# A change to a kernel

A Trainium2 kernel in Tile. Each change is traced through the code before it is run; then its result is given, and at the end why.

## The inputs

From the reference program:

~~~python
D_MODEL = 1024
BATCH = 1
SEQ = 512
DEPTH = 2
ROPE_THETA = 10000.0
QBLOCK = 128
NORM_EPS = 1e-6
NEG_INF = -1e30
MLA_HEADS = 8
MLA_Q_LORA = 384
MLA_KV_LORA = 256
MLA_NOPE = 64
MLA_ROPE = 32
MLA_V = 64
SWA_HEADS = 8
SWA_KV_HEADS = 2
SWA_HD = 64
SWA_WINDOW = 128
DIFF_HEADS = 4
DIFF_HD = 64
FOX_HEADS = 8
FOX_HD = 64
FORGET_BIAS_MEAN = 3.0
EVEN_WIDTH = MLA_HEADS * MLA_V + SWA_HEADS * SWA_HD
ODD_WIDTH = DIFF_HEADS * 2 * DIFF_HD + FOX_HEADS * FOX_HD
EVEN_SPLITS = [MLA_Q_LORA, MLA_KV_LORA, MLA_ROPE, SWA_HEADS * SWA_HD,
               SWA_KV_HEADS * SWA_HD, SWA_KV_HEADS * SWA_HD, EVEN_WIDTH]
ODD_SPLITS = [DIFF_HEADS * 2 * DIFF_HD, DIFF_HEADS * 2 * DIFF_HD, DIFF_HEADS * 2 * DIFF_HD,
              FOX_HEADS * FOX_HD, FOX_HEADS * FOX_HD, FOX_HEADS * FOX_HD, FOX_HEADS, ODD_WIDTH]
EVEN_IN = sum(EVEN_SPLITS)
ODD_IN = sum(ODD_SPLITS)
DEPTH_2 = 1
HEAD_DIM = D_MODEL // 16
NSA_HEADS = 6
NSA_KV_GROUPS = 2
CMP_BLOCK = 32
CMP_STRIDE = 16
def setup_inputs(seed=0):
    out = dict(first_inputs(seed))
    for name, value in second_inputs(seed + 1).items():
        if name != "x":
            out[name + "_2"] = value
    return out
def setup_inputs(seed=0):
    import zlib
    import numpy as np
    out = dict(_drawn_inputs(seed))
    spreads = {}
    factors = {'b_ada': 2.783,
     'g_pre': 4.689,
     'g_post': 5.957,
     'ev_q_norm': 8.0,
     'ev_kv_norm': 8.0,
     'ev_sinks': 8.0,
     'od_subln': 8.0,
     'cmp_pos_2': 8.0,
     'w_ck1_2': 4.346,
     'w_ck2_2': 4.326,
     'hg_norm_w_2': 5.814,
     'rel_bias_2': 4.435}
    for name, (base, spread) in spreads.items():
        noise = np.random.default_rng([zlib.crc32(name.encode()), seed]).standard_normal(out[name].shape)
        drawn = base * np.exp(spread * noise) if base else spread * noise
        out[name] = jnp.asarray(drawn.astype(out[name].dtype))
    for name, factor in factors.items():
        out[name] = (out[name] * factor).astype(out[name].dtype)
    return out
~~~

## The kernel

This version passes the check below. Parts that the changes do not touch are left out, as marked.

~~~python
import math
from collections import deque
from contextlib import ExitStack
import numpy as np
import concourse.bass as bass
from concourse import mybir
F32 = mybir.dt.float32
F32R = mybir.dt.float32r
AF = mybir.ActivationFunctionType
ALU = mybir.AluOpType
AX = mybir.AxisListType
PSUM = bass.MemoryType.PSUM
T = 512
D = 1024
NEG = -1e30
class Kern:
    def __init__(self, ctx, tc, I, O):
        self.tc, self.nc, self.I, self.O = tc, tc.nc, I, O
        self.sb = ctx.enter_context(tc.tile_pool(name="sb", bufs=1))
        self.ps = ctx.enter_context(tc.tile_pool(name="ps", bufs=1, space=PSUM))
# ... lines 21 to 24 left out
        self.fq = deque()
        self.rr = {}
# ... lines 27 to 37 stand in the diff
    def t(self, shape, tag, bufs=1, dt=F32):
        bufs = self.BUFS.get(tag, bufs)
        tag, bufs = self.ring(tag, bufs)
        self.n += 1
        return self.sb.tile(shape, dt, tag=tag, bufs=bufs, name=f"{tag}_{self.n}")
# ... lines 43 to 48 left out
    def p(self, tag, shape=(128, 512)):
        self.n += 1
        tag, bufs = self.ring(tag, self.PB[tag])
        return self.ps.tile(list(shape), F32, tag=tag, bufs=bufs, name=f"{tag}_{self.n}")
    def dram(self, shape):
        self.n += 1
        return self.dr.tile(shape, F32, tag=f"d{self.n}", name=f"d{self.n}")
    def load(self, name, shape, tag, bufs=1):
# ... lines 57 to 59 left out
    def mm(self, out, a, b, start, stop):
        self.nc.tensor.matmul(out, a, b, start=start, stop=stop, skip_group_check=True)
    def mm3(self, out, a, b, start, stop):
        (ah, al), (bh, bl) = a, b
        self.mm(out, ah, bh, start, False)
        self.mm(out, ah, bl, False, False)
        self.mm(out, al, bh, False, stop)
    def split(self, hi, lo, src, eng="act"):
        if eng == "act":
            self.nc.scalar.copy(hi, src)
        else:
            self.nc.vector.tensor_copy(hi, src)
        self.nc.vector.tensor_tensor(lo, src, hi.bitcast(F32), ALU.subtract)
    def wload(self, src, tag=None):
        n = src.shape[1]
# ... lines 75 to 81 stand in the diff
        with self.tc.high_priority(offset=self.WP):
            self.nc.sync.dma_start(raw[:, :n], src)
            if self.wm[0] == "act":
                self.nc.scalar.copy(hi[:, :n], raw[:, :n])
            else:
                self.nc.gpsimd.tensor_copy(hi[:, :n], raw[:, :n])
            eng = self.nc.gpsimd if self.wm[1] == "pool" else self.nc.vector
            eng.tensor_tensor(lo[:, :n], raw[:, :n], hi[:, :n].bitcast(F32), ALU.subtract)
        return hi, lo
    def rstd(self, ss, inv_n, eps, k=1):
        nc = self.nc
        m = self.t([128, 8], "st_m", 4)[:, :k]
        r = self.t([128, 8], "st_r", 6)[:, :k]
        u = self.t([128, 8], "st_u", 4)[:, :k]
        nc.vector.tensor_scalar(m, ss, inv_n, eps, ALU.mult, ALU.add)
        nc.scalar.activation(u, m, AF.Ln)
        nc.scalar.activation(r, u, AF.Exp, scale=-0.5)
        if k == 1:
            nc.vector.scalar_tensor_tensor(u, r, m, r, ALU.mult, ALU.mult)
        else:
            nc.vector.tensor_tensor(u, r, r, ALU.mult)
            nc.vector.tensor_tensor(u, u, m, ALU.mult)
        nc.vector.tensor_scalar(u, u, -0.5, 1.5, ALU.mult, ALU.add)
        nc.vector.tensor_tensor(r, r, u, ALU.mult)
        return r
    def sumsq(self, src, n):
        ss = self.t([128, 1], "ss", 6)
        j = self.t([128, 1024], "tmp", dt=mybir.dt.bfloat16)
        self.nc.scalar.activation(j[:, :n], src, AF.Square, accum_out=ss)
        return ss
    def tr(self, out, in_):
        k = in_.shape[0]
# ... lines 114 to 120 stand in the diff
        nc.vector.reciprocal(b, b)
        nc.vector.tensor_scalar(out, y, 0.0, None, ALU.min)
        nc.scalar.activation(out, out, AF.Exp)
        nc.vector.tensor_tensor(out, out, b, ALU.mult)
    def wada(self, layer, k, c0):
        raw = self.t([128, 1024], "wraw")
        self.nc.sync.dma_start(raw, self.I["w_ada"][layer, k * 128:(k + 1) * 128, c0:c0 + 1024])
        return raw
    def gemv_acc(self, acc, raw, k):
        c = self.cond[:, k:k + 1]
        if k == 0:
            self.nc.vector.tensor_scalar(acc, raw, c, None, ALU.mult)
        else:
            self.nc.vector.scalar_tensor_tensor(acc, raw, c, acc, ALU.mult, ALU.add)
    def gemv_cols(self, acc, bias, n=8):
        ps = self.p("o")
        out = self.t([128, 8], "modc", 6)
        for j in range(8):
            self.mm(ps[:, j:j + 1], acc[:, j * 128:(j + 1) * 128], self.ones[:, 0:1], j == 0, j == 7)
            if j % n == n - 1:
                self.nc.vector.tensor_tensor(out[:, j + 1 - n:j + 1], ps[:, j + 1 - n:j + 1], bias[:, j + 1 - n:j + 1], ALU.add)
        return out
    def gemv_steps(self, layer, parts, done):
        for part in parts:
            acc = self.t([128, 1024], "sa")
            for k in range(8):
                self.gemv_acc(acc, self.wada(layer, k, part * 1024), k)
                yield
            done(part, acc)
    def bg(self, n=1):
        for _ in range(n):
            next(self.back, None)
    def gate_sum(self, layer, acc):
        self.gsum = layer, acc
    def gate_row(self):
        nc = self.nc
        layer, acc = self.gsum
        rows = self.t([128, 2, 1024], "V")
        row, g = rows[:, 0], rows[:, 1]
        nc.sync.dma_start(row, self.I["b_gate"][layer:layer + 1, :].to_broadcast([128, 1024]))
        nc.sync.dma_start(g, self.I["g_post"][layer:layer + 1, :].to_broadcast([128, 1024]))
        for h in range(2):
            s = slice(h * 512, h * 512 + 512)
            ps = self.p("o")
            self.mm(ps, self.ones, acc[:, s], True, True)
            nc.vector.tensor_tensor(row[:, s], ps, row[:, s], ALU.add)
        nc.gpsimd.tensor_tensor(row, row, g, ALU.mult)
        return row
    def mod_a(self, layer, scale):
        a = self.t([128, 8], "moda", 2)
        self.nc.vector.scalar_tensor_tensor(a, scale, 1.0, self.gpre[:, layer * 8:layer * 8 + 8], ALU.add, ALU.mult)
        return a
    def hgen(self, b, xb, a=None, shift=None):
        nc = self.nc
        if a is not None:
            ss = self.sumsq(xb, 1024)
            r = self.rstd(ss, 1.0 / D, 1e-6)
            xr = self.t([128, 1024], "P")
            nc.scalar.mul(xr, xb, r)
        else:
            xr = xb
        for h in range(2):
            ps = self.p("s")
            for j in range(4):
                c = 4 * h + j
                self.tr(ps[:, j * 128:(j + 1) * 128], xr[:, c * 128:(c + 1) * 128])
            ps3 = ps.rearrange("p (j t) -> p j t", j=4)
            hh = self.HH[:, 4 * h:4 * h + 4, b * 128:(b + 1) * 128]
            hl = self.HL[:, 4 * h:4 * h + 4, b * 128:(b + 1) * 128]
            if a is not None:
                h32 = self.t([128, 4, 128], "tmp")
                for j in range(4):
                    c = 4 * h + j
                    nc.vector.tensor_scalar(h32[:, j, :], ps3[:, j, :], a[:, c:c + 1], shift[:, c:c + 1], ALU.mult, ALU.add)
                src = h32
            else:
                src = ps3
            self.split(hh, hl, src)
    def new_h(self):
        self.HH = self.t([128, 8, T], "hh", 1, F32R)
        self.HL = self.t([128, 8, T], "hl", 1, F32R)
    def zchunk(self, w, n=128):
        hi, lo = self.wload(w)
        self.bg(self.bgn)
        ps = self.p("acc")
        for k in range(8):
            s = slice(k * n, (k + 1) * n)
            self.mm3(ps[:n], (hi[:, s], lo[:, s]), (self.HH[:, k, :], self.HL[:, k, :]), k == 0, k == 7)
        return ps
    def tokgroup(self, w, n):
        kk = min(8, 1024 // n)
        ws = [self.wload(w[:, k0 * n:min(k0 + kk, 8) * n]) for k0 in range(0, 8, kk)]
        for b in range(4):
            bs = slice(b * 128, (b + 1) * 128)
# ... lines 215 to 233 left out
    def half_split(self, hi, lo, src, scale=None):
# ... lines 235 to 241 left out
    def stack_q(self, src, scale=None):
# ... lines 243 to 262 left out
    def hi_both(self, src, scale=None):
        kh, a, lo = (self.t([128, T], "qk", dt=F32R) for _ in range(3))
# ... lines 265 to 271 left out
    def softmax(self, blocks, smm, add, c, init=None):
        nc = self.nc
        tot = sum(blocks)
        P = self.t([128, 1280], "P")
# ... lines 276 to 292 left out
    def transp(self, P, offs, kbs):
        hi = self.t([128, 1664], "pth", dt=F32R)
        lo = self.t([128, 1664], "ptl", dt=F32R)
        for i in range(4):
# ... lines 297 to 302 left out
            if n == 1:
                v = lambda x: x[:, a:a + 128]
                src = ps[:, :128]
            else:
                v = lambda x: x[:, a:a + 384 * n].rearrange("p (j t) -> p j t", j=n)[:, :, :128] if a + 384 * n <= 1664 else \
                    x[:, a - 256:a - 256 + 384 * n].rearrange("p (j t) -> p j t", j=n)[:, :, 256:384]
                src = ps[:, :n * 128].rearrange("p (j t) -> p j t", j=n)
            self.split(v(hi), v(lo), src)
        return hi, lo
    def pv64(self, ps, PT, vhl, ranges, start=True, stop=True):
        hi, lo = PT
        n = len(ranges)
        for i, (kb, q0, q1) in enumerate(ranges):
# ... lines 316 to 318 left out
            self.mm(ps[0:64, q0:q1], v[:, 0:64], lo[:, s], False, stop and i == n - 1)
    def merge(self, o, ab, ps):
        nc = self.nc
        tmp = self.t([64, T], "tmp")
        nc.scalar.copy(tmp, ps[64:128])
        nc.vector.tensor_tensor(o[64 * ab:64 * ab + 64], ps[0:64], tmp, ALU.add)
    def fill(self, n=1):
        for _ in range(n):
            if self.fq:
# ... lines 328 to 339 stand in the diff
        self.credit += self.R[rate]
        while self.credit >= 1:
            self.credit -= 1
            self.fill()
# ... lines 344 to 367 left out
    def outproj(self, w, order, og, first, tags=(None,) * 4):
        wv = lambda h, fp: w[:, (h * 4 + fp) * 1024:(h * 4 + fp + 1) * 1024]
        acc = [self.p("acc" if b < self.PB["acc"] else "s") for b in range(4)]
        O = {}
        for i, fp in enumerate(order):
# ... lines 373 to 376 left out
            for b in range(4):
                bs = slice(b * 128, (b + 1) * 128)
# ... lines 379 to 385 left out
        for b in range(4):
            bs = slice(b * 128, (b + 1) * 128)
# ... lines 388 to 392 left out
            yield b, ps
    def residual(self, w, order, og, nxt):
        nc = self.nc
        grow = self.gate_row()
        yg = self.t([128, 4, 512], "V")
        s1 = [self.t([128, 1], "ss1", 4) for _ in range(4)]
        def first(b, ps):
            j = self.t([128, 1024], "tmp", dt=mybir.dt.bfloat16)
            nc.scalar.activation(j[:, :512], ps, AF.Square, accum_out=s1[b])
            nc.vector.tensor_tensor(yg[:, b, :], ps, grow[:, :512], ALU.mult)
        for b, ps in self.outproj(w, order, og, first, self.OT):
            xb = self.t([128, D], "P")
            nc.sync.dma_start(xb, self.xd[b])
            s2 = self.sumsq(ps, 512)
            y2 = self.t([128, 512], "tmp")
            nc.vector.tensor_tensor(y2, ps, grow[:, 512:], ALU.mult)
            ss = self.t([128, 1], "ss", 6)
            nc.vector.tensor_tensor(ss, s1[b], s2, ALU.add)
            r = self.rstd(ss, 1.0 / D, 1e-6)
            nc.vector.scalar_tensor_tensor(xb[:, :512], yg[:, b, :], r, xb[:, :512], ALU.mult, ALU.add)
            nc.vector.scalar_tensor_tensor(xb[:, 512:], y2, r, xb[:, 512:], ALU.mult, ALU.add)
            nxt(b, xb)
    def setup(self):
        nc = self.nc
        nc.scalar.preload_act_table_set("natural_log_exp_and_others")
        self.xd = [self.I["x"][b * 128:(b + 1) * 128, :] for b in range(4)]
        cc = self.load("c", [128, 8], "lamx")
# ... lines 420 to 430 left out
    def first_h(self):
        nc = self.nc
        acc = {}
        for part, tag in ((1, "pth"), (0, "sa")):
            acc[part] = self.t([128, 1024], tag)
            for k in range(8):
                raw = self.t([128, 1024], ("V", "og", "V", "V", "og")[(8 * part + k) % 5])
                nc.sync.dma_start(raw, self.I["w_ada"][0, k * 128:(k + 1) * 128, part * 1024:(part + 1) * 1024])
                self.gemv_acc(acc[part], raw, k)
            if part == 1:
                a = self.mod_a(0, self.gemv_cols(acc[1], self.bada[:, 8:16]))
                x0 = []
                for b in range(4):
                    xb = self.t([128, D], "P")
                    nc.sync.dma_start(xb, self.xd[b])
                    x0.append(xb)
        for xb in x0:
# ... lines 448 to 459 left out
        for c in range(8):
# ... lines 461 to 463 left out
            eng = nc.gpsimd if c % 3 == 2 else nc.vector
            eng.tensor_tensor(lo, x, hi.bitcast(F32), ALU.subtract)
    def mod_done(self, part, acc):
        self.modv[part] = self.gemv_cols(acc, self.bada[:, 16 + 8 * part:24 + 8 * part])
    def even(self):
        nc, I = self.nc, self.I
# ... lines 470 to 472 left out
        def nxt(n):
            nonlocal o
# ... lines 475 to 480 stand in the diff
        sinm = cst[:, 384:512].rearrange("p (b d) -> p b d", b=4)
        sink = self.t([128, 8], "sink")
        nc.sync.dma_start(sink, I["ev_sinks"].to_broadcast([128, 8]))
        nsink = self.t([128, 8], "nsink")
        nc.vector.tensor_scalar(nsink, sink, -1.0, None, ALU.mult)
        cs = self.load("rope64", [128, 2, T], "cs")
        self.cos, self.sin = cs[:, 0], cs[:, 1]
        self.cm = self.load("cm", [128, 512], "cm")
        o = 8 * (512 + 288)
# ... lines 490 to 495 stand in the diff
            r = self.rstd(self.sumsq(ps[:, :384], 384), 1.0 / 384, 1e-6)
            nc.vector.tensor_scalar(cqn[:, b, :], ps[:, :384], r, None, ALU.mult)
            sv = ps[:, 384:512].rearrange("p (g d) -> p g d", g=2)
            self.split(VS[:, b, :, 0, :], VS[:, b, :, 1, :], sv)
        ckn = self.t([128, 4, 288], "V")
        for b, ps in self.tokgroup(nxt(8 * 288), 288):
# ... lines 502 to 508 stand in the diff
        nc.vector.tensor_tensor(kr2[:, :, 0:16], z[:, :, 16:32], sinm[:, :, 0:16], ALU.mult)
        nc.vector.tensor_tensor(kr2[:, :, 16:32], z[:, :, 0:16], sinm[:, :, 16:32], ALU.mult)
        nc.vector.tensor_tensor(kr, kr, kr2, ALU.add)
# ... lines 512 to 523 left out
        def head(h):
            pr, ab = divmod(h, 2)
            if ab == 0:
                if pr < 3:
                    QS[pr + 1] = self.stack_q(self.rope(self.zchunk(nxt(1024))))
                ots[pr] = self.t([128, T], "tmp")
            kh, kl = KS[h // 4]
            q = QS[pr][ab]
            hs = slice(64 * ab, 64 * ab + 64)
            def smm(i, ps):
                k0 = max(i - 1, 0) * 128
                k1 = (i + 1) * 128
                qs = slice(i * 128, (i + 1) * 128)
                self.mm(ps, q[:, qs], kh[:, k0:k1], True, False)
                self.mm(ps, q[hs, qs], kl[hs, k0:k1], False, True)
            P, offs, nm, s = self.softmax(blocks, smm, lambda i: swm[:, 128:256] if i == 0 else swm, 0.125, nsink[:, h:h + 1])
            e = self.t([128, 4], "sk_e", 2)
            nc.scalar.activation(e, nm, AF.Exp, bias=sink[:, h:h + 1])
            nc.vector.tensor_tensor(s, s, e, ALU.add)
            nc.vector.reciprocal(s, s)
            self.normalise(P, offs, blocks, s)
            yield
            PT = self.transp(P, offs, kbs)
            yield
            po = self.p("o")
            self.pv64(po, PT, lambda kb: VS[:, kb, h // 4].rearrange("p a d -> p (a d)"), rng)
            self.merge(ots[pr], ab, po)
            if ab == 1:
                G2(pr, ots[pr])
        self.pipe((head(h) for h in range(8)), "swa")
# ... lines 554 to 556 left out
    def mla(self, cqn, ckn, kr, cosm, sinm, G1):
        nc, I = self.nc, self.I
# ... lines 559 to 561 left out
        for c in range(5):
            ps = self.p("acc")
            src = (lambda b: cqn[:, b, c * 128:(c + 1) * 128]) if c < 3 else (lambda b: ckn[:, b, (c - 3) * 128:(c - 2) * 128])
# ... lines 565 to 571 left out
        ps = self.p("acc")
# ... lines 573 to 576 left out
        hi, lo = self.wload(W[:, 0:768])
        QR = [(self.t([128, T], "qk", dt=F32R), self.t([128, T], "qk", dt=F32R)) for i in range(2)]
        qr = self.t([128, 4, 256], "P")
        for b in range(4):
            ps = self.p("acc")
            for k in range(3):
                s = slice(k * 256, (k + 1) * 256)
                bs = slice(b * 128, (b + 1) * 128)
# ... lines 585 to 597 left out
        hi, lo = self.wload(W[:, 768:1792])
        V = [self.t([128, 4, 4, 2, 64], "V", dt=F32R) for _ in range(2)]
# ... lines 600 to 638 left out
        qk = {0: pair_qk(0)}
        ots = {}
        def head(h):
            pr, ab = divmod(h, 2)
            if ab == 0:
                if pr < 3:
                    qk[pr + 1] = pair_qk(pr + 1)
                ots[pr] = self.t([128, T], "tmp")
            qh, ql, kh, kl = qk[pr][ab]
            def smm(i, ps):
                qs = slice(i * 128, (i + 1) * 128)
                n = (i + 1) * 128
                self.mm3(ps, (qh[:, qs], ql[:, qs]), (kh[:, :n], kl[:, :n]), True, True)
            P, offs, nm, s = self.softmax(blocks, smm, lambda i: self.cm[:, 384 - 128 * i:512], 96 ** -0.5)
            nc.vector.reciprocal(s, s)
            self.normalise(P, offs, blocks, s)
            yield
            PT = self.transp(P, offs, kbs)
            yield
            po = self.p("o")
            self.pv64(po, PT, lambda kb: V[h // 4][:, kb, h % 4].rearrange("p a d -> p (a d)"), rng)
            self.merge(ots[pr], ab, po)
            if ab == 1:
                G1(pr, ots[pr])
        self.pipe((head(h) for h in range(8)), "mla")
# ... lines 664 to 677 left out
    def rms_rows(self, ps, lhs, src, inv_n):
        nc = self.nc
        sq = self.t([128, T], "tmp")
        nc.scalar.activation(sq, src, AF.Square)
        self.mm(ps, lhs, sq, True, True)
        r = self.t([128, T], "tmp")
        nc.scalar.activation(r, ps, AF.Ln, scale=inv_n, bias=self.eps)
        nc.scalar.activation(r, r, AF.Exp, scale=-0.5)
        return r
    def odd(self, a1, sh1):
        nc, I = self.nc, self.I
        W = I["w_od"]
        off = 0
        def nxt(n):
            nonlocal off
            r = W[:, off:off + n]
            off += n
            return r
        lam_init = 0.8 - 0.6 * math.exp(-0.3)
        lp = self.t([128, 256], "tmp")
        nc.sync.dma_start(lp, I["od_lambda"].to_broadcast([128, 256]))
# ... lines 699 to 715 left out
        for i in range(2):
            n = 264 - 8 * i
            for b, ps in self.tokgroup(nxt(8 * n), n):
                v = ps[:, 0:256].rearrange("p (h d) -> p h d", h=2)
                self.split(VD[i][:, b, :, 0, :], VD[i][:, b, :, 1, :], v)
                if i == 0:
                    nc.vector.tensor_tensor(xx[:, b, :], ps[:, 256:264], fb, ALU.add)
        lf = self.t([128, 4, 8], "nsink")
        self.logsig(lf, xx, 32, (128, 4, 8))
        ps = self.p("acc")
        for b in range(4):
            self.mm(ps[0:8, b * 128:512], lf[:, b, :], ut[:, 0:512 - b * 128], b == 0, b == 3)
        FD = self.dram([2, 8, 4, 512])
        for i, sc in ((0, 8.0), (1, -8.0)):
            F = self.t([8, 2, T], "wraw", dt=F32R)
            nc.scalar.mul(F[:, 0, :], ps[0:8], sc)
            nc.vector.scalar_tensor_tensor(F[:, 1, :], ps[0:8], sc, F[:, 0, :].bitcast(F32), ALU.mult, ALU.subtract)
            nc.sync.dma_start(FD[i, :, 2 * i:2 * i + 2, :], F.bitcast(F32))
            one = self.t([8, 2, T], "wraw")
            nc.vector.memset(one, 1.0)
            nc.sync.dma_start(FD[i, :, 2 - 2 * i:4 - 2 * i, :], one)
        def proj_diff():
            q = self.stack_q(self.rope(self.zchunk(nxt(1024))))
            zk = self.rope(self.zchunk(nxt(1024)))
            ka, kb, kl = self.hi_both(zk)
            return q, (ka, kb), kl
        og0, og1 = (self.t([128, 4, T], "og") for _ in range(2))
        def attn_diff(h):
# ... lines 744 to 747 left out
            for ab in range(2):
                hs = slice(64 * ab, 64 * ab + 64)
# ... lines 750 to 754 left out
                P, offs, nm, sm = self.softmax(blocks, smm, lambda i: self.cm[:, 384 - 128 * i:512], 0.125)
# ... lines 756 to 770 left out
            po = self.p("o")
# ... lines 772 to 782 left out
        self.pipe((attn_diff(h) for h in range(4)), "diff")
# ... lines 784 to 790 left out
        def proj_fox(pr):
# ... lines 792 to 801 left out
            xb = self.t([128, T], "qk", dt=F32R)
# ... lines 803 to 809 left out
        def head(h):
            pr, ab = divmod(h, 2)
            if ab == 0 and pr < 3:
                pj[pr + 1] = proj_fox(pr + 1)
            q, q2, k, k2 = pj[pr]
            def smm(i, ps):
                qs = slice(i * 128, (i + 1) * 128)
                n = (i + 1) * 128
                self.mm(ps, q[ab][:, qs], k[ab][:, :n], True, False)
                self.mm(ps, q2[ab][:, qs], k2[ab][0:68, :n], False, True)
            P, offs, nm, sm = self.softmax(blocks, smm, lambda i: self.cm[:, 384 - 128 * i:512], 0.125)
            nc.vector.reciprocal(sm, sm)
            self.normalise(P, offs, blocks, sm)
            yield
            PT = self.transp(P, offs, kbs)
            yield
            po = self.p("o")
            self.pv64(po, PT, lambda kb: VF[h // 4][:, kb, h % 4].rearrange("p a d -> p (a d)"), rng)
            self.merge(og1[:, pr, :], ab, po)
        self.pipe((head(h) for h in range(8)), "fox")
# ... lines 830 to 832 left out
    def second(self):
        nc, I = self.nc, self.I
        W = I["w_2"]
        off = 0
        def nxt(n):
            nonlocal off
            r = W[:, off:off + n]
            off += n
            return r
        blocks, kbs, rng = self.causal()
        VG = self.t([128, 4, 384], "V")
        GZ = self.t([128, 4, 18], "tmp")
        for b, ps in self.tokgroup(W[:, 6144:6144 + 8 * 402], 402):
# ... lines 846 to 861 left out
        for b, ps in self.tokgroup(W[:, 4096:6144], 256):
# ... lines 863 to 922 left out
        w2 = self.load("w_c2", [128, 192], "wraw")
# ... lines 924 to 926 left out
        nc.vector.memset(KCL.bitcast(F32), 0.0)
        ps = self.p("acc")
# ... lines 929 to 937 stand in the diff
        for h in range(6):
            r = slice(32 * (h % 4), 32 * (h % 4) + 31)
            self.split(VC[h // 4][r, 0, :], VC[h // 4][r, 1, :], ps[0:31, 64 * (h // 3):64 * (h // 3) + 64])
        off = woff
        VN = self.t([128, 2, 4, 2, 2, 64], "V", dt=F32R)
        for b, ps in self.tokgroup(W[:, 2048:4096], 256):
            for i in range(2):
                v = ps[:, i * 128:i * 128 + 128].rearrange("p (h d) -> p h d", h=2)
                self.split(VN[:, i, b, :, 0, :], VN[:, i, b, :, 1, :], v)
# ... lines 947 to 1000 left out
        def head(h, i2):
            gg = h // 3
            if i2 == 0:
                BTs[h] = self.t([128, T], "qk")
                nc.sync.dma_start(BTs[h], bflat[h, 127:127 + 128 * 639].rearrange("(q d) -> q d", d=639)[:, 0:512])
            BT = BTs[h]
            q = Q[h // 2][h % 2]
            hs = slice(64 * (h % 2), 64 * (h % 2) + 64)
            kh, kl = KN[i2, gg]
            def smm(i, ps):
                qs = slice(i * 128, (i + 1) * 128)
                n = (i + 1) * 128
                self.mm(ps, q[:, qs], kh[:, :n], True, False)
                self.mm(ps, q[hs, qs], kl[hs, :n], False, True)
            P, offs, nm, sm = self.softmax8(blocks, smm, lambda i: BT[:, 384 - 128 * i:512])
            nc.vector.reciprocal(sm, sm)
            nc.vector.tensor_tensor(sm, sm, GS[:, :, 3 * h + 1 + i2], ALU.mult)
            self.normalise(P, offs, blocks, sm)
            yield
            PT = self.transp(P, offs, kbs)
            yield
            if i2 == 0:
                po = pos[h] = self.p("o")
                r = slice(32 * (h % 4), 32 * (h % 4) + 32)
                hi, lo = PCT[h // 4]
                v = VC[h // 4][r].rearrange("p a d -> p (a d)")
                self.mm(po, v, hi[r], True, False)
                self.mm(po[0:64], v[:, 0:64], lo[r], False, False)
            po = pos[h]
            self.pv64(po, PT, lambda kb: VN[:, i2, kb, gg].rearrange("p a d -> p (a d)"), rng, start=False, stop=i2 == 1)
            if i2 == 1:
                self.merge(og0[:, h // 2, :], h % 2, po)
        BTs = {}
        self.pipe((head(h, i2) for h in range(6) for i2 in range(2)), "nsa")
# ... lines 1035 to 1044 left out
    def stick(self, pre, VB, p, ab, ot):
        nc, I = self.nc, self.I
# ... lines 1047 to 1050 left out
        hs = slice(64 * ab, 64 * ab + 64)
# ... lines 1052 to 1072 left out
        lo = self.t([128, 1664], "ptl", dt=F32R)
# ... lines 1074 to 1088 left out
        po = self.p("o")
        self.pv64(po, (hi, lo), lambda kb: VB[:, kb, 2 * p + ab].rearrange("p a d -> p (a d)"), [(kb, kb * 128, 512) for kb in range(4)])
        self.merge(ot, ab, po)
    def hgrn(self, ws, VG, outs):
        nc, I = self.nc, self.I
# ... lines 1094 to 1108 left out
        nc.vector.tensor_scalar(alog, alog, -18.0 * math.log(10.0), None, ALU.add)
        cl = hc[:, 8:11]
        nc.vector.tensor_tensor(cl, l1m, alog, ALU.subtract)
        m1 = self.load("hmask0", [128, 4, 128], "cm")
        m2 = self.load("hmask1", [128, 1024], "cs")
# ... lines 1114 to 1120 stand in the diff
            L = self.t([128, T], "qk")
            key = self.t([128, T], "qk")
            q = self.t([128, T], "qk")
            cs = self.t([128, T], "qk")
            lf = self.t([128, T], "qk")
            self.logsig(L, pf, T, (128, T))
            nc.scalar.copy(q, pq)
            nc.vector.tensor_tensor(key, L, pf, ALU.subtract)
            nc.scalar.activation(key, key, AF.Exp, bias=l1m[:, cp])
            a = self.t([128, T], "tmp")
            nc.scalar.activation(a, L, AF.Abs, bias=cl[:, cp])
            nc.scalar.activation(a, a, AF.Exp, scale=-1.0)
            nc.scalar.activation(a, a, AF.Ln, bias=self.ones[:, 0:1])
            nc.vector.tensor_scalar(L, L, l1m[:, cp], alog[:, cp], ALU.add, ALU.max)
# ... lines 1135 to 1141 stand in the diff
            nc.gpsimd.tensor_tensor(Q8, Q8, q, ALU.mult)
            K8 = self.t([128, T], "qk")
# ... lines 1144 to 1167 stand in the diff
            lf2 = lf.rearrange("p (n t) -> p n t", t=2)[:, :, 1]
            nc.scalar.activation(E[:, 0, :], lf2, AF.Exp)
            nc.scalar.activation(E[:, 1, :], lf2, AF.Exp, scale=-1.0)
            Qb = self.t([128, 256, 2], "tmp")
            Kb = self.t([128, 256, 2], "tmp")
# ... lines 1173 to 1180 left out
            for ab in range(2):
                hs = slice(64 * ab, 64 * ab + 64)
                ps = self.p("s")
                for n in range(4):
# ... lines 1185 to 1226 stand in the diff
        lgb = self.t([128, 2, D], "V")
        lg, lb = lgb[:, 0], lgb[:, 1]
        nc.sync.dma_start(lg, I["ln_g"].to_broadcast([128, D]))
        nc.sync.dma_start(lb, I["ln_b"].to_broadcast([128, D]))
        vs = []
        def first(b, ps):
            v = self.t([128, D], "og" if b < 2 else "V")
            nc.sync.dma_start(v, self.xd[b])
            nc.vector.scalar_tensor_tensor(v[:, :512], v[:, :512], alpha, ps, ALU.mult, ALU.add)
            vs.append(v)
        for b, ps in self.outproj(w, order, og, first):
# ... lines 1238 to 1249 left out
def build(tc, I, O, stage=3):
    with ExitStack() as ctx:
        K = Kern(ctx, tc, I, O)
        nc = K.nc
        K.setup()
        K.modv = {}
        def done0(part, acc):
            K.mod_done(part, acc)
        def steps0():
            yield from K.gemv_steps(1, (0, 1), K.mod_done)
            yield from K.gemv_steps(0, (2,), lambda part, acc: K.gate_sum(0, acc))
        K.back = steps0()
        og = K.even()
        K.bg(100)
        put = lambda b, xb: nc.sync.dma_start(O["out"][b * 128:(b + 1) * 128, :], xb)
        if stage == 1:
            K.residual(I["w_out0"], [2, 3, 0, 1], og, put)
            return
        a1, sh1 = K.mod_a(1, K.modv[1]), K.modv[0]
        K.new_h()
        xd = K.dram([4, 128, D])
        def nxt(b, xb):
            nc.sync.dma_start(xd[b], xb)
            K.hgen(b, xb, a1, sh1)
        K.residual(I["w_out0"], [2, 3, 0, 1], og, nxt)
        K.xd = [xd[b] for b in range(4)]
        K.back = K.gemv_steps(1, (2,), lambda part, acc: K.gate_sum(1, acc))
        og = K.odd(a1, sh1)
        K.bg(100)
        if stage == 2:
            K.residual(I["w_out1"], [0, 1, 2, 3], og, put)
            return
        K.new_h()
        xd2 = K.dram([4, 128, D])
        def nxt2(b, xb):
            nc.sync.dma_start(xd2[b], xb)
            K.hgen(b, xb)
        K.residual(I["w_out1"], [0, 1, 2, 3], og, nxt2)
        K.xd = [xd2[b] for b in range(4)]
        tr = K.load("cst_2", [128, 512], "cst")
        K.strict = tr[:, 256:384]
        K.ones2 = tr[:, 384:512]
        K.tri = K.t([128, 128], "tri", 1, F32R)
        K.mones = K.t([128, 128], "mones", 1, F32R)
        nc.vector.tensor_copy(K.tri, tr[:, 0:128])
        nc.vector.tensor_copy(K.mones, tr[:, 128:256])
        og = K.second()
# ... lines 1297 to 1317 left out
    cm = np.zeros((128, 512), np.float32)
# ... lines 1319 to 1328 left out
    for li, w in enumerate((2, 4, 8, 16, 32, 64)):
# ... lines 1330 to 1411 left out
def kernel(**inputs):
# ... lines 1413 to 1417 left out
    arrays, I = {}, {}
    for name, a in arrs.items():
        arrays[f"in_{name}_dram"] = a
        I[name] = nc.dram_tensor(f"in_{name}_dram", a.shape, mybir.dt.from_np(a.dtype), kind="ExternalInput").ap()
    O = {"out": nc.dram_tensor("out_0_dram", (T, D), F32, kind="ExternalOutput").ap()}
# ... lines 1423 to 1426 left out
~~~

## The check

Each version is built for the chip and then run in the instruction-level simulator with its race detector on. The run must end, and the outputs must be finite and agree with the reference within bounds. A version can fail by a data race, a semaphore race, a deadlock, NaN or inf, wrong values, a read of memory that it has not written, or a refusal by the build. The simulator fills memory that was never written with NaN and refuses most reads of bytes that still belong to an earlier tile. Tile gives a tile its slot at its first write; tiles of one tag take their slots in the order in which the code first writes them, while other ready work may be reordered; a deadlock over slots is found when the kernel is built.

## Change 1, to the kernel above

~~~diff
--- before.py
+++ after.py
@@ -27,11 +27,13 @@
         self.credit = 0.0
     RR = ("wraw", "whi", "wlo", "tmp")
     WP = 200
+    WP0 = 200
     DQ = True
+    YF = ("sb",)
     BH = 1
     wm = ("act", "dve")
     WM = {}
-    R = {"swa": 1.0, "mla": 0.0, "diff": 0.5, "fox": 0.5, "hg": 0.5, "sb": 0.5, "nsa": 0.5}
+    R = {"swa": 1.0, "mla": 0.0, "diff": 0.5, "fox": 0.5, "hg": 1.0, "sb": 0.5, "nsa": 0.5}
     OT = (None, "og", "V", "og")
     PB = {"acc": 3, "s": 2, "t": 2, "o": 1}
     BUFS = {"wraw": 3, "whi": 4, "wlo": 4, "og": 2, "V": 3, "qk": 18, "tmp": 5, "P": 4, "pth": 2, "ptl": 1}
@@ -75,7 +77,7 @@
         raw = self.t([128, 1024], "wraw")
         if tag is None:
             hi = self.t([128, 1024], "whi", dt=F32R)
-            lo = self.t([128, 1024], "wlo", dt=F32R)
+            lo = raw.bitcast(F32R)
         else:
             both = self.t([128, 2, 1024], tag, dt=F32R)
             hi, lo = both[:, 0], both[:, 1]
@@ -114,7 +116,7 @@
         self.nc.tensor.transpose(out, in_, self.ident[:k, :k])
     def sigmoid(self, out, y, n):
         nc = self.nc
-        b = self.t([128, 128], "sgb", 1)[:, :n]
+        b = self.t([128, 72], "sgb", 1)[:, :n]
         nc.scalar.activation(b, y, AF.Abs)
         nc.scalar.activation(b, b, AF.Exp, scale=-1.0)
         nc.vector.tensor_scalar(b, b, 1.0, None, ALU.add)
@@ -328,12 +330,18 @@
                 self.fq.popleft()()
     def pipe(self, gens, rate):
         active = []
+        young = rate in self.YF
+        step = lambda l: [a for a in l if next(a, self) is not self]
         for g in gens:
-            active.append(g)
-            self.hook(rate)
-            active = [a for a in active if next(a, self) is not self]
+            if young:
+                new = step([g])
+                self.hook(rate)
+                active = step(active) + new
+            else:
+                self.hook(rate)
+                active = step(active + [g])
         while active:
-            active = [a for a in active if next(a, self) is not self]
+            active = step(active)
     def hook(self, rate):
         self.wm = self.WM.get(rate, ("act", "dve"))
         self.bg(self.BH)
@@ -475,6 +483,7 @@
             r = W[:, o:o + n]
             o += n
             return r
+        self.WP = self.WP0
         cst = self.load("cst_ev", [128, 512], "cst")
         swm = cst[:, 0:256]
         cosm = cst[:, 256:384].rearrange("p (b d) -> p b d", b=4)
@@ -490,6 +499,7 @@
         kz = self.rope(self.zchunk(nxt(1024)))
         qz = self.stack_q(self.rope(self.zchunk(nxt(1024))))
         oq, o = o, 0
+        self.WP = Kern.WP
         cqn = self.t([128, 4, 384], "V")
         VS = self.t([128, 4, 2, 2, 64], "V", dt=F32R)
         for b, ps in self.tokgroup(nxt(8 * 512), 512):
@@ -502,7 +512,7 @@
             r = self.rstd(self.sumsq(ps[:, :256], 256), 1.0 / 256, 1e-6)
             nc.vector.tensor_scalar(ckn[:, b, :256], ps[:, :256], r, None, ALU.mult)
             nc.scalar.copy(ckn[:, b, 256:288], ps[:, 256:288])
-        kr = self.t([128, 4, 32], "kr", 1)
+        kr = self.t([128, 4, 32], "tri", 1)
         kr2 = self.t([128, 4, 32], "tmp")
         z = ckn[:, :, 256:288]
         nc.vector.tensor_tensor(kr, z, cosm, ALU.mult)
@@ -929,9 +939,9 @@
         self.mm(ps[:, 0:62], w2[:, 0:128], hid["k"], True, True)
         kc = ps[:, 0:62].rearrange("p (g n) -> p g n", g=2)
         self.split(KCH[:, :, 0:31], KCL[:, :, 0:31], kc)
-        VC = [self.t([128, 2, 64], ("kr", "hS")[i], 1, F32R) for i in range(2)]
-        for i in range(2):
-            nc.vector.memset(VC[i].bitcast(F32), 0.0)
+        vc = self.t([128, 2, 2, 64], "hS", dt=F32R)
+        nc.vector.memset(vc.bitcast(F32), 0.0)
+        VC = [vc[:, i] for i in range(2)]
         ps = self.p("acc")
         for g in range(2):
             self.mm(ps[0:31, 64 * g:64 * g + 64], hid["v"][:, 31 * g:31 * g + 31], w2[:, 128:192], g == 0, g == 1)
@@ -1114,7 +1124,10 @@
         rst = m2[:, 512:1024]
         m2 = m2[:, 0:512].rearrange("p (a b) -> p a b", a=4)
         ones2 = self.ones2
-        for p in range(3):
+        ZZ = self.t([128, 2, 4, 2, 64], "sa")
+        nc.gpsimd.memset(ZZ, 0.0)
+        zi = [0]
+        def head(p):
             pf = self.zchunk(ws[2 * p])
             pq = self.zchunk(ws[2 * p + 1])
             cp = slice(p, p + 1)
@@ -1135,7 +1148,7 @@
             nc.vector.tensor_tensor(lf, L, a, ALU.add)
             nc.vector.tensor_tensor_scan(cs, rst, lf, 0.0, ALU.mult, ALU.add)
             c4 = cs.rearrange("p (b t) -> p b t", b=4)
-            dec = self.t([128, 4, 1], "hdec", 2)
+            dec = self.t([128, 4, 1], "hdec", 3)
             nc.scalar.activation(dec, c4[:, :, 127:128], AF.Exp)
             Q8 = self.t([128, T], "qk")
             nc.scalar.activation(Q8, cs, AF.Exp)
@@ -1144,24 +1157,27 @@
             nc.vector.tensor_tensor(K8.rearrange("p (b t) -> p b t", b=4), c4[:, :, 127:128].to_broadcast([128, 4, 128]), c4, ALU.subtract)
             nc.scalar.activation(K8, K8, AF.Exp)
             nc.gpsimd.tensor_tensor(K8, K8, key, ALU.mult)
+            yield
             pt = self.p("t")
             for n in range(3):
                 self.tr(pt[:, n * 128:(n + 1) * 128], K8[:, n * 128:(n + 1) * 128])
             KT = self.t([128, 384], "tmp")
             nc.scalar.copy(KT, pt[:, 0:384])
-            S = self.t([128, 3, 64], "hS", 1)
+            S = self.t([128, 3, 128], "hS")
+            nc.gpsimd.memset(S, 0.0)
             for n in range(3):
                 pu = self.p("t")
                 self.mm(pu[:, 0:128], KT[:, n * 128:(n + 1) * 128], VG[:, n, 128 * p:128 * p + 128], True, True)
                 for ab in range(2):
                     hs = slice(64 * ab, 64 * ab + 64)
-                    u = pu[hs, 64 * ab:64 * ab + 64]
+                    es = slice(64 * ab, 64 * ab + 64)
+                    u = pu[hs, es]
                     if n == 0:
-                        nc.vector.tensor_copy(S[hs, 0, :], u)
+                        nc.vector.tensor_copy(S[hs, 0, es], u)
                     else:
-                        nc.vector.scalar_tensor_tensor(S[hs, n, :], S[hs, n - 1, :], dec[hs, n], u, ALU.mult, ALU.add)
-            self.hook("hg")
-            A = [self.t([128, 4, 128], "qk") for _ in range(2)]
+                        nc.vector.scalar_tensor_tensor(S[hs, n, es], S[hs, n - 1, es], dec[hs, n], u, ALU.mult, ALU.add)
+            A2 = self.t([128, 2, 4, 128], "wraw")
+            A = [A2[:, ab] for ab in range(2)]
             mk = lambda i: (m1, m2)[i // 4][:, i % 4, :]
             mb = lambda i: (m1, m2)[i // 4][:, i % 4:i % 4 + 1, :].to_broadcast([128, 4, 128])
             E = self.t([128, 2, 256], "tmp")
@@ -1185,42 +1201,62 @@
                     bs = slice(n * 128, (n + 1) * 128)
                     self.mm(ps[:, bs], Kf[hs, bs], Qf[hs, bs], n == 0, n == 3)
                 nc.vector.tensor_tensor(A[ab], ps.rearrange("p (b t) -> p b t", b=4), mb(0), ALU.mult)
-            for li, wd in enumerate((2, 4, 8, 16, 32, 64)):
+            half = lambda x, wd: x.rearrange("p (n h t) -> p n h t", h=2, t=wd)[:, :, 1, :]
+            def factors(wd):
                 v = lambda x: x.rearrange("p (n h t) -> p n h t", h=2, t=wd)
                 cv, qv, kv = v(cs), v(q), v(key)
-                nb = 256 // wd
                 Gt = self.t([128, T], "tmp")
                 gv = v(Gt)
-                mid = cv[:, :, 0, wd - 1:wd].to_broadcast([128, nb, wd])
+                mid = cv[:, :, 0, wd - 1:wd].to_broadcast([128, 256 // wd, wd])
                 nc.vector.tensor_tensor(gv[:, :, 0, :], mid, cv[:, :, 0, :], ALU.subtract)
                 nc.vector.tensor_tensor(gv[:, :, 1, :], cv[:, :, 1, :], mid, ALU.subtract)
                 nc.scalar.activation(Gt, Gt, AF.Exp)
                 nc.gpsimd.tensor_tensor(gv[:, :, 0, :], gv[:, :, 0, :], kv[:, :, 0, :], ALU.mult)
-                nc.gpsimd.tensor_tensor(gv[:, :, 1, :], gv[:, :, 1, :], qv[:, :, 1, :], ALU.mult)
-                half = lambda x: x.rearrange("p (n h t) -> p n h t", h=2, t=wd)[:, :, 1, :]
+                Z = ZZ[:, zi[0] % 2]
+                zi[0] += 1
+                for ab, eng in ((0, nc.gpsimd), (1, nc.vector)):
+                    hs = slice(64 * ab, 64 * ab + 64)
+                    z = Z[hs, :, ab, :]
+                    x, y = half(Gt, wd)[hs], half(q, wd)[hs]
+                    if wd == 64:
+                        eng.tensor_tensor(z, x, y, ALU.mult)
+                    else:
+                        c = lambda a: a.rearrange("p (b n) t -> p b n t", b=4)
+                        eng.tensor_tensor(z.rearrange("p b (n t) -> p b n t", t=wd), c(x), c(y), ALU.mult)
+                return Gt, Z
+            def scores(li, wd, Gt, Z):
+                ps = self.p("s")
+                for n in range(4):
+                    bs = slice(n * 128, (n + 1) * 128)
+                    self.mm(ps[:, bs], Gt[:, bs], Z[:, n].rearrange("p a t -> p (a t)"), n == 0, n == 3)
+                ps4 = ps.rearrange("p (b a t) -> p a b t", a=2, t=64)
                 for ab in range(2):
-                    hs = slice(64 * ab, 64 * ab + 64)
-                    ps = self.p("s")
-                    for n in range(4):
-                        bs = slice(n * 128, (n + 1) * 128)
-                        self.mm(ps[:, n * 64:(n + 1) * 64].rearrange("p (n t) -> p n t", t=wd), Gt[hs, bs], half(Gt[hs, bs]), n == 0, n == 3)
-                    for_a = A[ab].rearrange("p b (n h t) -> p b n h t", h=2, t=wd)[:, :, :, 1, :]
-                    msk = mk(1 + li).rearrange("p (n h t) -> p n h t", h=2, t=wd)[:, :, 1, :]
-                    nc.vector.copy_predicated(for_a, msk.unsqueeze(1).to_broadcast([128, 4, 64 // wd, wd]).bitcast(mybir.dt.int32),
-                                              ps[:, 0:256].rearrange("p (b n t) -> p b n t", b=4, t=wd))
-            self.hook("hg")
+                    out = A[ab].rearrange("p b (n h t) -> p b n h t", h=2, t=wd)[:, :, :, 1, :]
+                    msk = half(mk(1 + li), wd).unsqueeze(1).to_broadcast([128, 4, 64 // wd, wd])
+                    nc.vector.copy_predicated(out, msk.bitcast(mybir.dt.int32), ps4[:, ab].rearrange("p b (n t) -> p b n t", t=wd))
+            prev = None
+            for li, wd in enumerate((2, 4, 8, 16, 32, 64)):
+                Gt = factors(wd)
+                if prev is not None:
+                    scores(*prev)
+                prev = li, wd, *Gt
+                if li % 2:
+                    self.hook("hg")
+            scores(*prev)
+            yield
             o32 = self.t([128, T], "tmp")
+            po = self.p("o")
+            bs = lambda n: slice(n * 128, (n + 1) * 128)
+            for n in range(1, 4):
+                self.mm(po[:, bs(n)], S[:, n - 1, :], Q8[:, bs(n)], n == 1, False)
             for ab in range(2):
                 hs = slice(64 * ab, 64 * ab + 64)
-                po = self.p("o")
                 for n in range(4):
-                    bs = slice(n * 128, (n + 1) * 128)
-                    self.mm(po[0:64, bs], VG[:, n, 128 * p + 64 * ab:128 * p + 64 * ab + 64], A[ab][:, n, :], n == 0, False)
-                    if n:
-                        self.mm(po[0:64, bs], S[hs, n - 1, :], Q8[hs, bs], False, n == 3)
-                nc.scalar.copy(o32[hs], po[0:64])
+                    self.mm(po[hs, bs(n)], VG[:, n, 128 * p + 64 * ab:128 * p + 64 * ab + 64], A[ab][:, n, :], False, ab == 1 and n == 3)
+            nc.scalar.copy(o32, po)
             r = self.rms_rows(self.p("s"), ones2, o32, 1.0 / 64)
             nc.vector.scalar_tensor_tensor(outs[p], o32, nw[:, cp], r, ALU.mult, ALU.mult)
+        self.pipe((head(p) for p in range(3)), "hg")
     def tail(self, w, order, og):
         nc, I = self.nc, self.I
         alpha = 2.0 ** 0.25
~~~

### Trace

**1. The diff in order.**
- Class constants: `WP0`, `YF` are new; `R["hg"]` goes from 0.5 to 1.0. `BUFS` is a context line and stays as it was: `wraw` 3, `whi` 4, `wlo` 4.
- `wload`: without a tag, `lo` becomes `raw.bitcast(F32R)` instead of a `wlo` tile.
- `sigmoid`: tag `sgb` shrinks to 72 columns.
- `pipe`: a "young" order for `sb`; the other rates go through `step`.
- `even`: `self.WP` is set twice; `kr` moves to tag `tri`.
- `second`: `VC` is two halves of one `hS` tile.
- `hgrn`: `head(p)` becomes a generator. It uses `ZZ` (tag `sa`), `hdec` 3, a wider `S` (`hS`), `A2` (tag `wraw`), full-partition score matmuls, one `po` bank, and `self.pipe(..., "hg")`.

**2. `wload` values.** The new write is `eng.tensor_tensor(lo[:, :n], raw[:, :n], hi[:, :n].bitcast(F32), ALU.subtract)` with `lo` over the same bytes as `raw`. Could the in-place write spoil its own input? Output and first input have identical addresses, and the operation is elementwise, so each element is read before its own replacement. The Trainium skill warns about a shifted partial overlap in the 2-port modes, and a two-tensor operation has none of those modes. The copy to `hi` reads `raw` earlier, and Tile orders that read before the write. The values close.

**3. `wload` lifetimes.** Previously `raw` died at the subtract, and `wlo` with 4 slots carried `lo` to the matmuls. Now a `wraw` slot is held until the last matmul that reads `lo`. How many untagged `wload` results must live together?

`tokgroup` gives the count: `kk = min(8, 1024 // n)` and `ws = [self.wload(...) for k0 in range(0, 8, kk)]`, all built before `for b in range(4)`.
- n = 256: kk = 4, so 2 results.
- n = 264 or 288: kk = 3, k0 = 0, 3, 6, so 3 results.
- n = 402: kk = 2, k0 = 0, 2, 4, 6, so 4 results.
- n = 512: kk = 2, again 4 results.

The old `whi` and `wlo` counts of 4 match this maximum. `wraw` has 3.

**4. The first 4-result call by hand.** In `even`, after the `kz` and `qz` chunks, comes `for b, ps in self.tokgroup(nxt(8 * 512), 512)`. Name its raw tiles r0 to r3, each 1024 fp32 columns. With three slots, whether kept as one pool of 3 or rotated by `ring`, r0, r1 and r2 occupy all of them once earlier users are gone. Tile gives r3 its slot at its first write, `self.nc.sync.dma_start(raw[:, :n], src)`. Tiles of one tag are first written in code order, so r3 cannot overtake the others, and it needs one of r0, r1, r2 to be released.

When is r0 released? Only after every access to it, including reads through `lo`. The `tokgroup` body past `bs = ...` is left out, so its exact matmul lines are unseen. However, `ws` covers disjoint K ranges of the same projection, and the caller takes a whole result per `b` (`ps[:, :384]` and `ps[:, 384:512]`). Each of the four token blocks therefore needs all eight K chunks, hence all four weight pieces. The last reader of r0 belongs to block b = 3.

**5. Could reordering break that wait?** Suppose the scheduler ran the r0, r1 and r2 matmuls of all four blocks first and left the r3 parts until later. Each block holds a PSUM accumulator until its sum is complete. `PB` gives `acc` 3 and `s` 2. If the blocks use `acc`, block 3 must wait for the bank of block 0, 1 or 2 to be evacuated, and each such evacuation needs r3. The cycle would be: r3's DMA waits for r0's release; r0 waits for block 3's matmul; block 3 waits for block 0's bank; block 0 waits for r3. The accumulator tag is in the left-out part. If four banks were available, a reorder would need blocks 1 to 3 to pass block 0's stalled chain. In program order the stall is plain: block 0's fourth piece precedes block 3's first piece on TensorE.

Does `high_priority(offset=self.WP)` help? It changes priority but creates no slot. Does `WP0 = 200` change anything? It equals `WP`, so no. Is `hi` a further limit? `whi` has exactly 4, so it does not bind. Nothing in the diff raises `wraw`, and `wload(tag=None)` has no alternative storage. The finding is a slot cycle, met at build in `even`, and again at `tokgroup(W[:, 6144:6144 + 8 * 402], 402)`.

**6. `A2` in `wraw`.** Its size is 2·4·128·4 = 4096 bytes, the same as a raw tile, so it fits. It lives across `yield` while hooks and the next head's two `zchunk` calls request more `wraw` tiles. Can that stall? With three slots it adds pressure, but the final readers of `A[ab]` in the earlier head do not depend on the later head's chunks, so ready work could pass. This is a possible stall, weaker than step 5.

**7. `ZZ` and `scores`.** Does a stale half contaminate the product? `nc.gpsimd.memset(ZZ, 0.0)` covers both buffers. `Z[hs, :, ab, :]` is written only on its own 64 partitions and column half, so off-diagonal blocks stay zero. Each block's matmul has K = 128 and 128 columns, and four of them fill 512 columns, one bank. `n == 0` starts the group, and later columns find their bits clear. `ps4` splits (b a t) as written. For wd = 2, `half` gives 128 groups of... T/(2·2) = 128 by 2, viewed as 4 × 32 × 2, which matches `z` at 4 × 64. For wd = 64 it is 4 × 64 directly. Both inputs of each product begin on the same partition. Closed.

**8. `po` accumulation.** `n == 1` starts on columns 128 to 255 across all 128 partitions and clears the whole bank's bits. Blocks 2 and 3 overwrite. Block 0 is first written by the `A` matmuls on `hs`; quadrants 0–1 and 2–3 are separate, so each half overwrites and its other columns add. All columns are covered before `nc.scalar.copy(o32, po)`. The zeroed off-diagonal part of `S` keeps the full-K state product correct. Closed.

**9. Small moves.** `kr` in `tri` is 128 fp32 columns, the later `tri` size, and `K.tri` is created only after the MLA phase. `sgb` at 72 columns equals 4·18, the `GZ` width; the calls to `sigmoid` are left out. `vc` is 1024 bytes per partition and `S` 1536 in the same tag, written in sequence. GpSimd touches only SBUF in the new lines. `pipe` for `hg` still appends, hooks and steps. No fault found here.

**10. Weighing.** The step 5 cycle is met first, during the build, long before `hgrn`; the step 6 pressure is secondary. The forecast is a deadlock over the three `wraw` slots, since four live `lo` halves are needed. The remaining doubt is the unseen `ring` and `tokgroup` bodies.

Verdict before the run: it deadlocks (chance of passing: 7 in 100).

### Result

The version deadlocked.

~~~text
DeadlockException: Deadlock detected!
Tile hS_1353_6766 (needed by I-6767, InstMemset from kernel.py::1167) is waiting for a slot of tag 'hS' of pool 'sb' (bufs=1); all of that tag's slots are held by hS_1305_6496.
Tile subln_722_3263 (needed by I-3264, InstDMACopy from kernel.py::60) is waiting for a slot of tag 'subln' of pool 'sb' (bufs=1); all of that tag's slots are held by subln_379_1785.
Tile sink_723_3266 (needed by I-3267, InstDMACopy from kernel.py::721) is waiting for a slot of tag 'sink' of pool 'sb' (bufs=1); all of that tag's slots are held by sink_76_306.
Tile cst_724_3268 (needed by I-3269, InstDMACopy from kernel.py::60) is waiting for a slot of tag 'cst' of pool 'sb' (bufs=1); all of that tag's slots are held by cst_75_304.
Tile cm_1277_6332 (needed by I-6333, InstDMACopy from kernel.py::60) is waiting for a slot of tag 'cm' of pool 'sb' (bufs=1); all of that tag's slots are held by cm_79_312.
Tile cs_1278_6334 (needed by I-6335, InstDMACopy from kernel.py::60) is waiting for a slot of tag 'cs' of pool 'sb' (bufs=1); all of that tag's slots are held by cs_78_310.
Tile wrawr1_106_428 (needed by I-430, InstDMACopy from kernel.py::85) is waiting for a slot of tag 'wrawr1' of pool 'sb' (bufs=1); all of that tag's slots are held by wrawr1_100_413.
Tile wrawr2_133_594 (needed by I-596, InstDMACopy from kernel.py::85) is waiting for a slot of tag 'wrawr2' of pool 'sb' (bufs=1); all of that tag's slots are held by wrawr2_102_418.
Tile acc_126_553 (needed by I-554, InstMatmult from kernel.py::63) is waiting for a slot of tag 'acc' of pool 'ps' (bufs=3); all of that tag's slots are held by acc_108_433, acc_114_473, acc_120_513.
Tile wrawr0_135_599 (needed by I-601, InstDMACopy from kernel.py::85) is waiting for a slot of tag 'wrawr0' of pool 'sb' (bufs=1); all of that tag's slots are held by wrawr0_104_423.
[cut]
~~~

## Trying a fix

Step 5 found it. `wrawr1_106_428` is r3, waiting on r0, `wrawr1_100_413`; `acc_126_553` is block 3, waiting on three partial sums. Six slots cover four live `lo` halves, with two spare for `A2` and prefetch, from space the unused `wlo` slots leave.

~~~diff
--- before.py
+++ after.py
@@ -37,5 +37,5 @@
     OT = (None, "og", "V", "og")
     PB = {"acc": 3, "s": 2, "t": 2, "o": 1}
-    BUFS = {"wraw": 3, "whi": 4, "wlo": 4, "og": 2, "V": 3, "qk": 18, "tmp": 5, "P": 4, "pth": 2, "ptl": 1}
+    BUFS = {"wraw": 6, "whi": 4, "wlo": 4, "og": 2, "V": 3, "qk": 18, "tmp": 5, "P": 4, "pth": 2, "ptl": 1}
     def t(self, shape, tag, bufs=1, dt=F32):
         bufs = self.BUFS.get(tag, bufs)
~~~

All four pieces of a `tokgroup` get storage before block 0 needs the last one. Three more 4096-byte slots replace four `wlo` slots, so the space should fit even with the wider `S`, provided no left-out line uses `wlo`. In `hgrn`, `A2` and the next head's two chunks fit in the ring. The remaining risk is a second fault in the pipelined `hgrn`, or a left-out `sigmoid` call wider than 72. Chance of passing: 77 in 100.

The patched version was refused by the build.

~~~text
DOES NOT COMPILE: [INTERNAL_ERROR] [NCC_INLA001] Unhandled exception with message: === BIR verification failed ===
Reason: Instruction output is consumed by FP32r matmult I-435 but is not rounded to FP32r
Instruction: I-415
Opcode: DMACopy
Instruction Source: (DMACopy: I-415)Source Kernel "kernel:"File "kernel.py",line 85
Output index: 0
Argument AP:
Access Pattern: [[1024,128],[1,1024]]
Offset: 0
Memory Location: {wrawr4_100_413}@SB<0,197344>(128x4096)#Internal DebugInfo: <wrawr4_100_413||[128, 1024]>
[cut]
~~~

### A second try, on top of the first

The first try's cause held: the build passes the slot cycle, and a second fault that the deadlock hid now shows. I-415 is the `dma_start` of `wload` into `wrawr4_100_413`, the first raw piece of the 512-wide `tokgroup`. I-435, an FP32r matmul, reads that memory through `lo`. The subtract does write FP32r, but the DMA writes the same location unrounded, and the verifier refuses that writer. The changed line `lo = raw.bitcast(F32R)` sets this off for every untagged `wload`. So `lo` needs memory that only the subtract writes: its `wlo` tile, with four slots. Then `raw` dies at the subtract, four live pieces no longer hold `wraw`, and three slots return the space. `hi` and the tagged `both` already have their own tiles.

~~~diff
--- before.py
+++ after.py
@@ -37,5 +37,5 @@
     OT = (None, "og", "V", "og")
     PB = {"acc": 3, "s": 2, "t": 2, "o": 1}
-    BUFS = {"wraw": 6, "whi": 4, "wlo": 4, "og": 2, "V": 3, "qk": 18, "tmp": 5, "P": 4, "pth": 2, "ptl": 1}
+    BUFS = {"wraw": 3, "whi": 4, "wlo": 4, "og": 2, "V": 3, "qk": 18, "tmp": 5, "P": 4, "pth": 2, "ptl": 1}
     def t(self, shape, tag, bufs=1, dt=F32):
         bufs = self.BUFS.get(tag, bufs)
@@ -78,5 +78,5 @@
         if tag is None:
             hi = self.t([128, 1024], "whi", dt=F32R)
-            lo = raw.bitcast(F32R)
+            lo = self.t([128, 1024], "wlo", dt=F32R)
         else:
             both = self.t([128, 2, 1024], tag, dt=F32R)
~~~

No FP32r matmul reads a DMA-written weight tile any more, and four `lo` pieces fit in `wlo`. Space is nearly that of the passing kernel: the wider `S` adds 768 bytes, while `kr` and `sgb` return 736. The risks are that small excess with the third `hdec` slot, and `A2` holding one of three `wraw` slots while the next head loads two chunks. The earlier head's end does not need those chunks, so a pass is likelier. Chance of passing: 77 in 100.

The patched version passed the check.

The pass confirms that a separate `wlo` tile clears both the slot cycle and the rounding refusal. It cures the fault and gives up one part of the change, the aliased `lo`; `A2` stays in `wraw`. The first try's space argument supposed that no left-out line uses `wlo`. The patched version was not run on a chip. The separate `wlo` tile with `wraw` still at six was not tested.

## Why change 1 failed

Two rules decide the case. By Tile's rule a slot is free only after the last access to its tile, and an alias counts as access. So four slots under `lo` are enough for the first fault.

The second rule is the build's, read from its refusal: a DMA that loads a weight from the kernel's inputs and does not round it to FP32r may not write a tile that an FP32r matmul reads. It does not bar every unrounded writer: the passing kernel clears `VC` by a `memset` through `bitcast(F32)`, and the build accepts it. The refusal named the DMA although the subtract writes the same bytes later. More slots cannot meet that rule while `lo` shares its bytes with `raw`.

Before the change the separate `wlo` tile met both rules: its four slots carried the results to the matmuls, and only the rounding subtract wrote them.

On a chip. The build stops while the instructions are being ordered, so no program exists and nothing reaches a chip.

The trace in hindsight. The forecast was right about the first fault. Steps 3 and 4 decided it, and both hold. Step 4 rested on the left-out `tokgroup` body, and step 5 on an unseen accumulator tag; the message settles the tag as `acc` and shows `ring` as three rings of one slot.

Step 2 followed values and order only; it did not ask whether the DMA may write bytes that an FP32r matmul reads through the alias. The deadlock hid that fault until the first try.

The second stop of step 5, at n = 402, was not met on its own, and the patched version builds past it. The possible stall of step 6 did not occur there, with `A2` in `wraw` and three slots.

To carry over. When a result is made an alias of its staging buffer, recount that buffer's slots against the largest number of results alive at once, since the slot is now held until the last reader of the result. Then check that every writer of the shared bytes, the staging DMA included, may feed that reader.
